# A change to a kernel

A Trainium2 kernel in Tile for eight cores. Each change is traced through the code before it is run; then its result is given, and at the end why.

## The inputs

From the reference program:

~~~python
D_MODEL = 1024
BATCH = 1
SEQ = 512
DEPTH = 1
N_MEM = 256
RMS_EPS = 1e-6
GN_EPS = 1e-5
ATT_HEADS = 8
ATT_HEAD_DIM = 64
ATT_WIDTH = ATT_HEADS * ATT_HEAD_DIM
ROT_DIM = ATT_HEAD_DIM // 4
ROPE_THETA = 500000.0
DILATED_PATTERNS = ((128, 1), (512, 4), (2048, 16))
RET_HEADS = 4
RET_HEAD_DIM = 128
RET_WIDTH = RET_HEADS * RET_HEAD_DIM
RET_CHUNK = 128
RET_ROPE_THETA = 10000.0
MIX_WIDTH = ATT_WIDTH + RET_WIDTH
IN_PROJ_WIDTH = 3 * ATT_WIDTH + 4 * RET_WIDTH
XATT_HEADS = 4
XATT_HEAD_DIM = D_MODEL // XATT_HEADS
FFN_HIDDEN = -(-(8 * D_MODEL) // (3 * 256)) * 256
kernel_name = "hymba_dilated_retention_hybrid_layer"
_drawn_inputs = setup_float32
def setup_float32(seed: int = 0) -> dict:
    key = jax.random.key(0)
    ks = jax.random.split(key, 20)
    def w(k, shape, fan_in):
        return jax.random.normal(k, shape, jnp.float32) * (fan_in ** -0.5)
    def gain(k, n):
        return 1.0 + 0.05 * jax.random.normal(k, (DEPTH, n), jnp.float32)
    return {
        "x": jax.random.normal(ks[0], (BATCH, SEQ, D_MODEL), jnp.float32),
        "mem": jax.random.normal(ks[1], (BATCH, N_MEM, D_MODEL), jnp.float32),
        "pre_mix_g": gain(ks[2], D_MODEL),
        "post_mix_g": gain(ks[3], D_MODEL),
        "w_in": w(ks[4], (DEPTH, D_MODEL, IN_PROJ_WIDTH), D_MODEL),
        "attn_gn_g": gain(ks[5], ATT_WIDTH),
        "ret_gn_g": gain(ks[6], RET_WIDTH),
        "w_out": w(ks[7], (DEPTH, MIX_WIDTH, D_MODEL), MIX_WIDTH),
        "pre_mem_g": gain(ks[8], D_MODEL),
        "post_mem_g": gain(ks[9], D_MODEL),
        "mem_norm_g": gain(ks[10], D_MODEL),
        "w_q_mem": w(ks[11], (DEPTH, D_MODEL, D_MODEL), D_MODEL),
        "w_kv_mem": w(ks[12], (DEPTH, D_MODEL, 2 * D_MODEL), D_MODEL),
        "w_o_mem": w(ks[13], (DEPTH, D_MODEL, D_MODEL), D_MODEL),
        "pre_ffn_g": gain(ks[14], D_MODEL),
        "post_ffn_g": gain(ks[15], D_MODEL),
        "w_gate_up": w(ks[16], (DEPTH, D_MODEL, 2 * FFN_HIDDEN), D_MODEL),
        "w_down": w(ks[17], (DEPTH, FFN_HIDDEN, D_MODEL), FFN_HIDDEN),
    }
def setup_float32(seed=0):
    import zlib
    import numpy as np
    out = dict(_drawn_inputs(seed))
    spreads = {}
    factors = {'ret_gn_g': 2.731}
    for name, (base, spread) in spreads.items():
        noise = np.random.default_rng([zlib.crc32(name.encode()), seed]).standard_normal(out[name].shape)
        drawn = base * np.exp(spread * noise) if base else spread * noise
        out[name] = __import__('jax').numpy.asarray(drawn.astype(out[name].dtype))
    for name, factor in factors.items():
        out[name] = (out[name] * factor).astype(out[name].dtype)
    return out
def setup_inputs():
    return {k: jnp.asarray(v).astype(jnp.bfloat16) for k, v in setup_float32(0).items()}
~~~

## The kernel

This version passes the check below. Parts that the changes do not touch are left out, as marked.

~~~python
import math
import ml_dtypes
import numpy as np
import concourse.bass as bass
from concourse import mybir
F32 = mybir.dt.float32
BF = mybir.dt.bfloat16
AF = mybir.ActivationFunctionType
OP = mybir.AluOpType
AX = mybir.AxisListType
GROUPS = [list(range(8))]
def input_shard_spec():
    return {"w_down": (None, ("core_a", "core_b", "hbm"), None)}
def _tables():
    p = np.arange(128)
    pos = (np.arange(4)[None, :] * 128 + p[:, None]).astype(np.float64)
    ident = np.eye(128)
    causal = (p[None, :] >= p[:, None]).astype(np.float64)
    inv = 10000.0 ** (-(np.arange(0, 128, 2) / 128.0))
    ang = pos[:, :, None] * inv
    cosr = np.cos(ang).reshape(128, 256)
    sinr = np.sin(ang).reshape(128, 256)
# ... lines 23 to 32 left out
    pair = np.concatenate([(p[:, None] % w) == (p[None, :] % w) for w in (64, 32)], 1).astype(np.float32)
    gam = np.zeros((4, 128, 8), np.float32)
# ... lines 35 to 39 left out
def kernel(tc, ins, outs):
    nc = tc.nc
    out = outs[0]
    V, S, G, T = nc.vector, nc.scalar, nc.gpsimd, nc.tensor
# ... lines 44 to 58 left out
    ET = mybir.EngineType
    with tc.sbuf_pool(name="sb", bufs=1) as sb, tc.sbuf_pool(name="wk", bufs=2) as wk, tc.psum_pool(name="ps", bufs=1) as ps:
        def B(i, shape, dt=F32):
            return ps.tile(shape, dt, tag=f"b{i}", name=f"b{i}")
        yA = sb.tile([128, 8, 64], BF, name="yA")
        GA = sb.tile([128, 8, 8, 128], BF, name="GA")
        VOA = sb.tile([128, 8, 1024], BF, name="VOA")
        hA = [sb.tile([128, 4, 8, 64], BF, name=f"hA{i}") for i in range(2)]
        RA = sb.tile([128, 8, 64], F32, name="RA")
        pA = [sb.tile([128, 8, 256], BF, name=f"pA{i}") for i in range(2)]
        oA = [sb.tile([128, 8, 256], BF, name=f"oA{i}") for i in range(2)]
        every = [yA, GA, VOA, hA[0], hA[1], RA, pA[0], pA[1], oA[0], oA[1]]
        with tc.collective(replica_groups=GROUPS, shared_outs=[e[:] for e in every], sems=len(every)) as cc, tc.manual_schedule(engines={ET.PE, ET.Pool, ET.Activation, ET.DVE}):
            def send(i, src, **kw):
                inc = cc.remote_dma_broadcast_einops(every[i][:], src, remote_sem=cc.sems[i], **kw)
                cc.wait_inc(cc.sems[i], inc, acquire=[every[i][:]])
            grow = sb.tile([128, 128], BF, name="grow")
            grow2 = sb.tile([128, 128], BF, name="grow2")
            V.memset(grow[:], 0.0)
            V.memset(grow2[:], 0.0)
            nhalf = sb.tile([128, 8], F32, name="nhalf")
            V.memset(nhalf[:], -0.5)
            ones1 = sb.tile([1, 64], BF, name="ones1")
            V.memset(ones1[:], 1.0)
            warm = sb.tile([128, 512], BF, name="warm")
            V.memset(warm[:], 0.0)
            ident = sb.tile([128, 128], BF, name="ident")
            S.dma_start(out=ident[:], in_=ident_d[:, :])
            S.dma_start(out=grow[0:8, :], in_=ins["pre_mix_g"][0, :].rearrange("(k p) -> k p", p=128))
            x_sb = sb.tile([128, 4, 1024], BF, tag="a8", name="x_sb")
# ... lines 89 to 92 left out
            watt = sb.tile([128, 8, 192], BF, tag="d3", name="watt")
            for j in range(3):
                dma(out=watt[:, :, j * 64:(j + 1) * 64], in_=win[:, :, j, bass.ds(c64, 64)])
            bfa = sb.tile([128, 256], BF, name="bfa")
# ... lines 97 to 99 left out
            wret = sb.tile([128, 8, 448], BF, tag="c7", name="wret")
            def load_wret(kc):
                ks = slice(kc * 4, kc * 4 + 4)
                dma(out=wret[:, ks, 0:128], in_=win[:, ks, 3, bass.ds(c128, 128)])
                dma(out=wret[:, ks, 128:256], in_=win[:, ks, 4, bass.ds(c128, 128)])
                dma(out=wret[:, ks, 256:320], in_=win[:, ks, 5, bass.ds(c64, 64)])
                dma(out=wret[:, ks, 320:384], in_=win[:, ks, 5, bass.ds(oth64, 64)])
                dma(out=wret[:, ks, 384:448], in_=win[:, ks, 6, bass.ds(c64, 64)])
            load_wret(0)
            amask = sb.tile([128, 512], F32, name="amask")
            dma(out=amask[:], in_=amask_d[:, :])
            load_wret(1)
            mem = sb.tile([128, 1024], BF, tag="e2", name="mem")
            dma(out=mem[:], in_=ins["mem"][0, bass.ds((pid % 2) * 128, 128), :])
            bfb = sb.tile([128, 640], BF, name="bfb")
# ... lines 115 to 118 left out
            gam = sb.tile([128, 8], F32, name="gam")
# ... lines 120 to 124 left out
            wkv = sb.tile([128, 8, 512], BF, tag="a8", name="wkv")
# ... lines 126 to 130 left out
            wq = sb.tile([128, 8, 256], BF, name="wq")
# ... lines 132 to 135 left out
            wo = sb.tile([128, 2, 1024], BF, name="wo")
# ... lines 137 to 139 left out
            xown = sb.tile([128, 512], BF, name="xown")
            for n in range(2):
                dma(out=xown[n * 64:(n + 1) * 64, :], in_=ins["x"][0, bass.ds(c64, 64), n * 512:(n + 1) * 512])
            pair = sb.tile([128, 256], F32, name="pair")
            dma(out=pair[:], in_=pair_d[:, :])
            prow = sb.tile([1, 3, 1024], BF, name="prow")
            for i, nme in enumerate(["post_mix_g", "post_mem_g", "post_ffn_g"]):
                dma(out=prow[:, i, :], in_=ins[nme][0:1, :])
            wout = sb.tile([128, 8, 1024], BF, name="wout")
# ... lines 149 to 151 left out
            def rsq(ssum, n, eps, name, w=1):
                v = sb.tile([128, w], F32, name=name + "v")
                r = sb.tile([128, w], F32, name=name)
                V.tensor_scalar(v[:], ssum, 1.0 / n, eps, OP.mult, OP.add)
                G.tensor_tensor(r[:], v[:], nhalf[:, 0:w], OP.pow)
                return r, v
            def fill(n, bank):
                wps = B(bank, [128, 512])
                for _ in range(n):
                    T.matmul(wps[:], warm[:, 0:128], warm[:], start=True, stop=True)
            def gk(i, w):
                return gcol[:, i * 8:(i + 1) * 8].unsqueeze(2).to_broadcast([128, 8, w])
            fill(6, 5)
            gcol = sb.tile([128, 40], F32, name="gcol")
            ss1 = sb.tile([128, 4], F32, name="ss1")
            rstd1 = sb.tile([128, 4], F32, name="rstd1")
            xT = sb.tile([128, 8, 512], BF, tag="b8", name="xT")
            attP = [B(i, [128, 2, 256]) for i in range(2)]
            retP = [B(2 + i, [128, 512]) for i in range(3)]
            def att_proj(t):
                for k in range(8):
                    T.matmul(attP[t // 2][:, t % 2, 0:192], xT[:, k, t * 128:(t + 1) * 128], watt[:, k, :], start=(k == 0), stop=(k == 7))
            def ret_proj(t, kc):
                for k in range(kc * 4, kc * 4 + 4):
                    T.matmul(retP[t][:, 0:448], xT[:, k, t * 128:(t + 1) * 128], wret[:, k, :], start=(k == 0), stop=(k == 7))
            gps = B(3, [128, 8], BF)
            T.transpose(gps[:], grow[0:8, :], ident[0:8, 0:8])
            V.tensor_copy(gcol[:, 0:8], gps[:])
            for t in range(4):
                junk = wk.tile([128, 1024], BF, tag="junk", name="junk")
# ... lines 182 to 188 left out
                else:
                    xp = B((6, 4, 6, 7)[t], [128, 8, 128], BF)
                    for k in range(8):
                        T.transpose(xp[:, k, :], x_sb[:, t, k * 128:(k + 1) * 128], ident[:])
                    V.tensor_tensor(xT[:, :, t * 128:(t + 1) * 128], xp[:], gk(0, 128), OP.mult)
                if t < 3:
                    fill(2, 5)
                sv = wk.tile([128, 1], F32, name="sv")
                G.tensor_scalar(sv[:], ss1[:, t:t + 1], 1.0 / 1024, 1e-6, OP.mult, OP.add)
                G.tensor_tensor(rstd1[:, t:t + 1], sv[:], nhalf[:, 0:1], OP.pow)
            retP.append(B(5, [128, 512]))
            aqkv = sb.tile([128, 4, 192], BF, name="aqkv")
            for tp in range(2):
                for t in (tp * 2, tp * 2 + 1):
                    att_proj(t)
                for t in (tp * 2, tp * 2 + 1):
                    S.activation(aqkv[:, t, :], attP[tp][:, t % 2, 0:192], AF.Copy, scale=rstd1[:, t:t + 1])
            ret_proj(0, 0)
            qk8 = aqkv[:, :, 0:128].rearrange("p t (j f) -> p t j f", j=2)
            ta = wk.tile([128, 4, 2, 16], F32, name="ta")
            tb = wk.tile([128, 4, 2, 16], F32, name="tb")
            V.tensor_tensor(ta[:], qk8[:, :, :, 0:16], acos, OP.mult)
            V.tensor_tensor(tb[:, :, :, 0:8], qk8[:, :, :, 8:16], asin[:, :, :, 0:8], OP.mult)
            V.tensor_tensor(tb[:, :, :, 8:16], qk8[:, :, :, 0:8], asin[:, :, :, 8:16], OP.mult)
            V.tensor_tensor(qk8[:, :, :, 0:16], ta[:], tb[:], OP.add)
            aTp = B(6, [128, 4, 128], BF)
            for t in range(4):
                T.transpose(aTp[:, t, :], aqkv[:, t, 0:128], ident[:])
            ret_proj(1, 0)
            aqT = sb.tile([64, 512], BF, name="aqT")
            akT = sb.tile([64, 512], BF, name="akT")
            V.tensor_copy(aqT[:], aTp[0:64].rearrange("p t f -> p (t f)"))
            S.copy(akT[:], aTp[64:128].rearrange("p t f -> p (t f)"))
            y_sb = sb.tile([128, 4, 128], BF, name="y_sb")
            amx = sb.tile([128, 4], F32, name="amx")
            anb = sb.tile([128, 4], F32, name="anb")
            al = sb.tile([128, 4], F32, name="al")
            aO = B(7, [128, 4, 64])
            ape, apT = {}, {}
            def att_s(t):
                n = (t + 1) * 128
                asp = B(t % 2, [128, 512])
                T.matmul(asp[:, 0:n], aqT[:, t * 128:(t + 1) * 128], akT[:, 0:n], start=True, stop=True)
                sm = wk.tile([128, 512], F32, tag="sm", name="sm")
                V.tensor_tensor_reduce(sm[:, 0:n], asp[:, 0:n], amask[:, 512 - n:512], 1.0, -3e38, OP.add, OP.max, amx[:, t:t + 1])
                V.tensor_scalar(anb[:, t:t + 1], amx[:, t:t + 1], -0.125, None, OP.mult)
                ape[t] = wk.tile([128, 512], BF, name=f"pe{t % 2}")
                S.activation(ape[t][:, 0:n], sm[:, 0:n], AF.Exp, bias=anb[:, t:t + 1], scale=0.125, accum_out=al[:, t:t + 1])
            def att_t(t0):
                n = 2 * t0 + 3
                pTp = B(6, [128, 7, 128], BF)
                pT = wk.tile([128, 7, 128], BF, name="pT")
                i = 0
                for t in (t0, t0 + 1):
                    for J in range(t + 1):
                        T.transpose(pTp[:, i, :], ape[t][:, J * 128:(J + 1) * 128], ident[:])
                        apT[t, J] = pT[:, i, :]
                        i += 1
                V.tensor_copy(pT[:, 0:n], pTp[:, 0:n])
            def att_o(t):
                for J in range(t + 1):
                    T.matmul(aO[:, t, :], apT[t, J], aqkv[:, J, 128:192], start=(J == 0), stop=(J == t))
            rsb = sb.tile([128, 4, 448], BF, name="rsb")
            rrot = sb.tile([128, 4, 2, 128], BF, name="rrot")
            rc = [wk.tile([128, 2, 2, 2, 64], BF, name="rc") for _ in range(2)]
            rs = [wk.tile([128, 2, 2, 2, 64], BF, name="rs") for _ in range(2)]
            def ret_ev(t):
                S.activation(rsb[:, t, :], retP[t][:, 0:448], AF.Copy, scale=rstd1[:, t:t + 1])
            def ret_rope(tp):
                t0 = tp * 2
                q4 = rsb[:, t0:t0 + 2, 0:256].rearrange("p t (a f) -> p t a f", a=4)
                cb = cosr[:, t0:t0 + 2, :].unsqueeze(2).to_broadcast([128, 2, 4, 64])
                sbc = sinr[:, t0:t0 + 2, :].unsqueeze(2).to_broadcast([128, 2, 4, 64])
                V.tensor_tensor(rc[tp][:].rearrange("p t j h f -> p t (j h) f"), q4, cb, OP.mult)
                V.tensor_tensor(rs[tp][:].rearrange("p t j h f -> p t (j h) f"), q4, sbc, OP.mult)
                rc4 = rc[tp][:].rearrange("p t j h f -> p (t j) h f")
                rs4 = rs[tp][:].rearrange("p t j h f -> p (t j) h f")
                ro = rrot[:, t0:t0 + 2].rearrange("p t j (h f) -> p (t j) h f", h=2)
                V.tensor_tensor(ro[:, :, 0, :], rc4[:, :, 0, :], rs4[:, :, 1, :], OP.subtract)
                V.tensor_tensor(ro[:, :, 1, :], rc4[:, :, 1, :], rs4[:, :, 0, :], OP.add)
            ssm = sb.tile([128, 1], F32, name="ssm")
            memn = sb.tile([128, 1024], BF, tag="f2", name="memn")
            att_s(0)
            att_s(1)
            ret_proj(2, 0)
            att_s(2)
            ret_proj(3, 0)
            att_s(3)
            ret_proj(0, 1)
            junk = wk.tile([128, 1024], BF, tag="junk", name="junk")
            S.activation(junk[:], mem[:], AF.Square, accum_out=ssm[:])
            vm = sb.tile([128, 1], F32, name="vm")
            rstm = sb.tile([128, 1], F32, name="rstm")
            G.tensor_scalar(vm[:], ssm[:], 1.0 / 1024, 1e-6, OP.mult, OP.add)
            G.tensor_tensor(rstm[:], vm[:], nhalf[:, 0:1], OP.pow)
            ret_ev(0)
            ret_proj(1, 1)
            ret_ev(1)
            att_t(0)
            ret_proj(2, 1)
            ret_ev(2)
            ret_rope(0)
            V.tensor_scalar(memn[:], mem[:], rstm[:], None, OP.mult)
            ret_proj(3, 1)
            ret_ev(3)
            rT = [B(2 + j, [128, 4, 128], BF) for j in range(2)]
            def ret_t(tp):
                for t in (tp * 2, tp * 2 + 1):
                    for j in range(2):
                        T.transpose(rT[j][:, t, :], rrot[:, t, j, :], ident[:])
            ret_t(0)
            att_o(0)
            att_o(1)
            mTp = B(1, [128, 8, 128], BF)
            for k in range(8):
                T.transpose(mTp[:, k, :], memn[:, k * 128:(k + 1) * 128], ident[:])
            ret_rope(1)
            att_t(2)
            ret_t(1)
            rqT = sb.tile([128, 512], BF, name="rqT")
            rkT = sb.tile([128, 512], BF, name="rkT")
            V.tensor_copy(rqT[:], rT[0][:].rearrange("p t f -> p (t f)"))
            S.copy(rkT[:], rT[1][:].rearrange("p t f -> p (t f)"))
            att_o(2)
            att_o(3)
            gps2 = B(4, [128, 64], BF)
            T.transpose(gps2[:, 0:25], grow2[0:25, :], ident[0:25, 0:25])
            V.tensor_copy(gcol[:, 8:33], gps2[:, 0:25])
            rO = B(0, [128, 4, 128])
            rST = sb.tile([128, 4, 512], BF, name="rST")
            for J, bk in enumerate((4, 5, 2, 3)):
                sp = B(bk, [128, 512])
                n = 512 - 128 * J
                T.matmul(sp[:, 0:n], rkT[:, J * 128:(J + 1) * 128], rqT[:, J * 128:512], start=True, stop=True)
                V.scalar_tensor_tensor(rST[:, J, J * 128:(J + 1) * 128], sp[:, 0:128], gam[:, 4 + J:5 + J], causal, OP.mult, OP.mult)
                if J < 3:
                    S.activation(rST[:, J, (J + 1) * 128:512], sp[:, 128:n], AF.Copy, scale=gam[:, 4 + J:5 + J])
            memT = sb.tile([128, 8, 128], BF, name="memT")
            V.tensor_tensor(memT[:, 0:4], mTp[:, 0:4], gcol[:, 8:12].unsqueeze(2).to_broadcast([128, 4, 128]), OP.mult)
            asq = wk.tile([128, 4, 64], F32, name="asq")
            S.activation(asq[:], aO[:], AF.Square)
            rth = sb.tile([128, 4, 64], F32, name="rth")
            S.activation(rth[:], rsb[:, :, 384:448], AF.Tanh, scale=0.5)
            wqT = sb.tile([128, 2, 1024], BF, name="wqT")
            wp = [B((4, 5)[d], [128, 8, 128], BF) for d in range(2)]
            def wq_t(d):
                for k in range(8):
                    T.transpose(wp[d][:, k, :], wq[:, k, d * 128:(d + 1) * 128], ident[:])
                for hh in range(2):
                    S.copy(wqT[:, d, hh * 512:(hh + 1) * 512], wp[d][:, hh * 4:hh * 4 + 4, :].rearrange("p k f -> p (k f)"))
            for t in range(4):
                for J in range(t + 1):
                    T.matmul(rO[:, t, :], rST[:, J, t * 128:(t + 1) * 128], rsb[:, J, 256:384], start=(J == 0), stop=(J == t))
            ass = sb.tile([128, 4], F32, name="ass")
            V.tensor_reduce(ass[:], asq[:], AX.X, OP.add)
            al2 = sb.tile([128, 4], F32, name="al2")
            V.scalar_tensor_tensor(al2[:], al[:], 1e-6, al[:], OP.mult, OP.mult)
            av = sb.tile([128, 4], F32, name="av")
            V.scalar_tensor_tensor(av[:], ass[:], 1.0 / 64, al2[:], OP.mult, OP.add)
            ars = sb.tile([128, 4], F32, name="ars")
            G.tensor_tensor(ars[:], av[:], nhalf[:, 0:4], OP.pow)
            wq_t(0)
            wq_t(1)
            rst = sb.tile([128, 4, 6], F32, name="rst")
            rmv = sb.tile([128, 4, 2], F32, name="rmv")
            rve = sb.tile([128, 4], F32, name="rve")
            rrs = sb.tile([128, 4], F32, name="rrs")
            rn = sb.tile([128, 4, 64], F32, name="rn")
            rgs = sb.tile([128, 4, 64], F32, name="rgs")
            for t in range(4):
                V.bn_stats(rst[:, t, :], rO[:, t, :])
            for t in range(4):
                V.bn_aggr(rmv[:, t, :], rst[:, t, :])
            V.scalar_tensor_tensor(rve[:], rmv[:, :, 1], 4.0, gam[:, 0:4], OP.mult, OP.add)
            G.tensor_tensor(rrs[:], rve[:], nhalf[:, 0:4], OP.pow)
            V.tensor_tensor(memT[:, 4:8], mTp[:, 4:8], gcol[:, 12:16].unsqueeze(2).to_broadcast([128, 4, 128]), OP.mult)
            V.scalar_tensor_tensor(rgs[:], rth[:], 1.0, rsb[:, :, 384:448], OP.add, OP.mult)
            for t in range(4):
                V.scalar_tensor_tensor(rn[:, t, :], rO[:, t, 0:64], rmv[:, t, 0:1], rgs[:, t, :], OP.subtract, OP.mult)
            V.tensor_tensor(y_sb[:, :, 64:128], rn[:], rrs[:].unsqueeze(2).to_broadcast([128, 4, 64]), OP.mult)
            V.tensor_tensor(y_sb[:, :, 0:64], aO[:], ars[:].unsqueeze(2).to_broadcast([128, 4, 64]), OP.mult)
            kvp = B(6, [128, 4, 128])
            kvT = sb.tile([128, 4, 128], BF, name="kvT")
            def kv_mm(d):
                for k in range(8):
                    T.matmul(kvp[:, d, :], wkv[:, k, d * 128:(d + 1) * 128], memT[:, k, :], start=(k == 0), stop=(k == 7))
            kv_mm(0)
            kv_mm(1)
# ... lines 377 to 379 left out
            yT = sb.tile([128, 512], BF, name="yT")
# ... lines 381 to 385 left out
            Gm = sb.tile([128, 8, 128], BF, tag="e2", name="Gm")
            gp = [B((4, 5)[hh], [128, 4, 128]) for hh in range(2)]
            for hh in range(2):
                for k in range(4):
                    kk = hh * 4 + k
                    for d in range(2):
                        T.matmul(gp[hh][:, k, :], wqT[:, d, kk * 128:(kk + 1) * 128], kvT[:, d, :], start=(d == 0), stop=(d == 1))
                V.tensor_tensor(Gm[:, hh * 4:hh * 4 + 4, :], gp[hh][:], gcol[:, 16 + hh * 4:20 + hh * 4].unsqueeze(2).to_broadcast([128, 4, 128]), OP.mult)
            send(1, Gm[:], repeat="R p k m -> S p k R m")
            VOm = sb.tile([128, 1024], BF, tag="f2", name="VOm")
            for hh in range(2):
                vp = B((0, 3)[hh], [128, 512])
                for d in range(2):
                    T.matmul(vp[:], kvT[:, 2 + d, :], wo[:, d, hh * 512:(hh + 1) * 512], start=(d == 0), stop=(d == 1))
                S.copy(VOm[:, hh * 512:(hh + 1) * 512], vp[:])
            send(2, VOm[:], repeat="R p c -> S p R c")
            def square_sum(src, w=256):
                jk = wk.tile([128, w], BF, name=f"jk{w}")
                s1 = wk.tile([128, 1], F32, name="s1")
                S.activation(jk[:], src, AF.Square, accum_out=s1[:])
                return s1
            def pair_sum(parts, bank, pr=0):
                tot = B(bank, [128, 1])
                for i, s1 in enumerate(parts):
                    T.matmul(tot[:], pair[:, pr * 128:(pr + 1) * 128], s1[:], start=(i == 0), stop=(i == len(parts) - 1))
                return tot
            def row_mm(banks, groups, lhs, rhs):
                ya = [B(b, [128, 256]) for b in banks]
                for g in groups:
                    for ch in range(2):
                        for r in g:
                            for n in range(2):
                                T.matmul(ya[ch][n * 64:(n + 1) * 64, :], lhs(r), rhs(r, n * 512 + ch * 256), start=(r == groups[0][0]), stop=(r == groups[-1][-1]))
                return ya
            def post_add(ya, i, res, nm):
                tmp = wk.tile([128, 512], F32, tag="sm", name="ptmp")
                xn = sb.tile([128, 512], BF, name=nm)
                sq = [square_sum(ya[0][:])]
                V.tensor_tensor(tmp[:, 0:256], ya[0][:], gpost[:, i, 0:256], OP.mult)
                sq.append(square_sum(ya[1][:]))
                fill(2, 5)
                tot = pair_sum(sq, 6)
                fill(6, 5)
                rs_, _ = rsq(tot[:], 1024, 1e-6, nm + "r")
                V.tensor_tensor(tmp[:, 256:512], ya[1][:], gpost[:, i, 256:512], OP.mult)
                for ch in range(2):
                    V.scalar_tensor_tensor(xn[:, ch * 256:(ch + 1) * 256], tmp[:, ch * 256:(ch + 1) * 256], rs_[:], res[:, ch * 256:(ch + 1) * 256], OP.mult, OP.add)
                return xn
            gpost = sb.tile([128, 2, 512], BF, name="gpost")
            gpostq = sb.tile([128, 256], BF, name="gpostq")
# ... lines 436 to 446 left out
            wgu = sb.tile([128, 8, 2, 352], BF, name="wgu")
# ... lines 448 to 454 left out
            x1T = sb.tile([128, 4, 2, 64], BF, name="x1T")
# ... lines 456 to 472 left out
            r2s = sb.tile([128, 1], F32, name="r2s")
            V.tensor_scalar(r2s[:], r2[:], 1.0 / 16, None, OP.mult)
            fill(6, 5)
            cmx = sb.tile([128, 2], F32, name="cmx")
            cnb = sb.tile([128, 2], F32, name="cnb")
            cl = sb.tile([128, 2], F32, name="cl")
            crl = sb.tile([128, 2], F32, name="crl")
            cp = sb.tile([128, 2, 256], BF, name="cp")
            cT = sb.tile([128, 4, 2, 64], BF, name="cT")
# ... lines 482 to 485 left out
            for h in range(2):
# ... lines 487 to 492 left out
                if h == 0:
                    fill(2, 5)
            ya = row_mm((2, 7), [[0, 4, 1, 5], [2, 6, 3, 7]], lambda r: cT[:, r % 4, r // 4, :], lambda r, c: VOA[:, r, c:c + 256])
            x2 = post_add(ya, 1, x1, "x2")
            hT = [sb.tile([128, 2, 2, 64], BF, name=f"hT{i}") for i in range(2)]
            g3 = gcol[:, 24:32].rearrange("p (n c) -> p c n", n=2)
            sq = []
            for i in range(2):
                hTp = B((4, 1)[i], [128, 2, 2, 64], BF)
                for c in range(2):
                    cc_ = i * 2 + c
                    T.transpose(hTp[:, c].rearrange("p n f -> p (n f)"), x2[:, cc_ * 128:(cc_ + 1) * 128], ident[:])
                V.tensor_tensor(hT[i][:], hTp[:], g3[:, i * 2:i * 2 + 2, :].unsqueeze(3).to_broadcast([128, 2, 2, 64]), OP.mult)
                send(3 + i, hT[i][:].rearrange("p c n f -> p (c n) f"), repeat="R p k f -> S p k R f")
                sq.append(square_sum(x2[:, i * 256:(i + 1) * 256]))
            fill(2, 7)
            tot = pair_sum(sq, 6)
            r3, _ = rsq(tot[:], 1024, 1e-6, "r3")
            fill(4, 7)
            Rp = B(1, [128, 64])
            T.matmul(Rp[:], r3[0:64, :].to_broadcast([64, 128]), pair[0:64, 0:64], start=True, stop=True)
            Rm = sb.tile([128, 64], F32, name="Rm")
            V.tensor_copy(Rm[:], Rp[:])
            send(5, Rm[:], repeat="R p f -> S p R f")
            x2q = [sb.tile([128, 256], BF, name=f"x2q{i}") for i in range(2)]
            for hf in range(2):
                for q in range(4):
                    dma(out=x2q[hf][q * 32:(q + 1) * 32, :], in_=x2[(q // 2) * 64 + hf * 32:(q // 2) * 64 + hf * 32 + 32, (q % 2) * 256:(q % 2) * 256 + 256])
            wd = sb.tile([128, 3, 1024], BF, tag="c7", name="wd")
            V.tensor_copy(wd[0:1, 0, 0:1], hT[1][0:1, 0, 0, 0:1])
            V.tensor_copy(wd[0:1, 2, 0:1], hT[1][0:1, 0, 0, 0:1])
            dma(out=wd[:, 0:2, :], in_=ins["w_down"][0, 0:256, :].rearrange("(k p) c -> p k c", p=128))
            dma(out=wd[0:96, 2, :], in_=ins["w_down"][0, 256:352, :])
            fill(8, 7)
            RAh = RA[:].rearrange("p r (h f) -> p h r f", h=2)
            hid = sb.tile([128, 3, 2, 8, 32], BF, tag="d3", name="hid")
            gu = [[B(ht * 2 + j, [128, 8, 2, 32]) for j in range(2)] for ht in range(3)]
            def up_mm(i, ht):
                w = 128 if ht < 2 else 96
                for j in range(2):
                    for kk in range(4):
                        c, n = i * 2 + kk // 2, kk % 2
                        T.matmul(gu[ht][j][0:w].rearrange("p r h f -> p (r h f)"), wgu[:, n * 4 + c, j, ht * 128:ht * 128 + w], hA[i][:, kk].rearrange("p r f -> p (r f)"), start=(i == 0 and kk == 0), stop=(i == 1 and kk == 3))
            for ht in range(3):
                up_mm(0, ht)
            eps4 = []
            for hf in range(2):
                s1 = square_sum(x2q[hf][:], 256)
                tot = pair_sum([s1], 7, 1)
                v = sb.tile([128, 1], F32, name=f"eps4{hf}")
                V.tensor_scalar(v[:], tot[:], 4e-6 / 1024, 4e-12, OP.mult, OP.add)
                eps4.append(v)
            for ht in range(3):
                up_mm(1, ht)
                w = 128 if ht < 2 else 96
                gv, uv = [gu[ht][j][0:w].rearrange("p r h f -> p h r f") for j in range(2)]
                parts = [(0, 2)] if ht < 2 else [(0, 1), (1, 2)]
                gt = wk.tile([128, 2, 8, 32], F32, tag="junk", name="gt")
                th = wk.tile([128, 2, 8, 32], F32, tag="sm", name="th")
                gw = wk.tile([128, 2, 8, 32], F32, name="gw")
# ... lines 553 to 559 left out
            part_ = sb.tile([128, 2, 8, 256], BF, tag="b8", name="part")
            part = [part_[:, i] for i in range(2)]
            for hf in range(2):
                for sp_ in range(4):
                    dp = B(((6, 7, 0, 1), (2, 3, 4, 5))[hf][sp_], [128, 2, 256])
                    for s2 in range(2):
                        s_ = sp_ * 2 + s2
                        for ht in range(3):
                            w = 128 if ht < 2 else 96
                            for q in range(4):
                                T.matmul(dp[q * 32:(q + 1) * 32, s2, :], hid[0:w, ht, hf, s_, :], wd[0:w, ht, q * 256:(q + 1) * 256], start=(ht == 0), stop=(ht == 2), tile_position=(0, q * 32))
                    (S.copy if sp_ % 2 == 0 else V.tensor_copy)(part[hf][:, sp_ * 2:sp_ * 2 + 2, :], dp[:])
                send(6 + hf, part[hf], rearrange="R p S f -> S p R f")
            for hf in range(2):
                y4 = B(6 + hf, [128, 256])
                for r in range(8):
                    T.matmul(y4[:], ident[:], pA[hf][:, r, :], start=(r == 0), stop=(r == 7))
                s1 = square_sum(y4[:], 256)
                tot = pair_sum([s1], hf, 1)
                r4, _ = rsq(tot[:], 1024, eps4[hf][:], f"r4{hf}")
                tmp = wk.tile([128, 256], F32, tag="sm", name="tmp4")
                V.tensor_tensor(tmp[:], y4[:], gpostq[:], OP.mult)
                x3 = sb.tile([128, 256], BF, name=f"x3{hf}")
                V.scalar_tensor_tensor(x3[:], tmp[:], r4[:], x2q[hf][:], OP.mult, OP.add)
                send(8 + hf, x3[:], repeat="R p f -> S p R f")
                for q in range(4):
                    dma(out=out[0, :, q * 256:(q + 1) * 256].rearrange("(r h p) f -> h p r f", h=2, p=32)[hf], in_=oA[hf][q * 32:(q + 1) * 32, :, :])
~~~

## The check

Each version is built for the chip and then run in the instruction-level simulator with its race detector on. The run must end, and the outputs must be finite and agree with the reference within bounds. A version can fail by a data race, a semaphore race, a deadlock, NaN or inf, wrong values, a read of memory that it has not written, or a refusal by the build. The simulator fills memory that was never written with NaN and refuses most reads of bytes that still belong to an earlier tile. Tile gives a tile its slot at its first write; tiles of one tag take their slots in the order in which the code first writes them, while other ready work may be reordered; a deadlock over slots is found when the kernel is built. The race detector takes semaphore waits and drains, with what follows from them, as order. Queue order serves between TensorE's matmuls and transposes, except in the row-tile case below; on another engine it does not order a compute instruction's write after an earlier compute instruction's read, whatever the distance. It also counts as data races, when nothing orders them, two engines on one PSUM bank and 32-partition quadrant, reads included; two matmuls from different row tiles of one tiling mode into one bank and quadrant; and two Pool instructions in which different Q7 cores both read or both write the same 16 partitions, the cores being counted from each operand's start partition. A wait on an engine's compute instruction covers its earlier compute instructions. Most reads of SBUF or PSUM bytes last written under another tensor's name are refused, padding included.

## Change 1, to the kernel above

~~~diff
--- before.py
+++ after.py
@@ -63,11 +63,11 @@
         yA = sb.tile([128, 8, 64], BF, name="yA")
         GA = sb.tile([128, 8, 8, 128], BF, name="GA")
         VOA = sb.tile([128, 8, 1024], BF, name="VOA")
-        hA = [sb.tile([128, 4, 8, 64], BF, name=f"hA{i}") for i in range(2)]
+        hA = [sb.tile([128, 2, 8, 64], BF, name=f"hA{i}") for i in range(4)]
         RA = sb.tile([128, 8, 64], F32, name="RA")
         pA = [sb.tile([128, 8, 256], BF, name=f"pA{i}") for i in range(2)]
         oA = [sb.tile([128, 8, 256], BF, name=f"oA{i}") for i in range(2)]
-        every = [yA, GA, VOA, hA[0], hA[1], RA, pA[0], pA[1], oA[0], oA[1]]
+        every = [yA, GA, VOA, *hA, RA, *pA, *oA]
         with tc.collective(replica_groups=GROUPS, shared_outs=[e[:] for e in every], sems=len(every)) as cc, tc.manual_schedule(engines={ET.PE, ET.Pool, ET.Activation, ET.DVE}):
             def send(i, src, **kw):
                 inc = cc.remote_dma_broadcast_einops(every[i][:], src, remote_sem=cc.sems[i], **kw)
@@ -171,9 +171,10 @@
             def att_proj(t):
                 for k in range(8):
                     T.matmul(attP[t // 2][:, t % 2, 0:192], xT[:, k, t * 128:(t + 1) * 128], watt[:, k, :], start=(k == 0), stop=(k == 7))
-            def ret_proj(t, kc):
-                for k in range(kc * 4, kc * 4 + 4):
+            def ret_proj(t, ks):
+                for k in ks:
                     T.matmul(retP[t][:, 0:448], xT[:, k, t * 128:(t + 1) * 128], wret[:, k, :], start=(k == 0), stop=(k == 7))
+            c0, c1 = range(4), range(4, 8)
             gps = B(3, [128, 8], BF)
             T.transpose(gps[:], grow[0:8, :], ident[0:8, 0:8])
             V.tensor_copy(gcol[:, 0:8], gps[:])
@@ -191,7 +192,7 @@
                     for k in range(8):
                         T.transpose(xp[:, k, :], x_sb[:, t, k * 128:(k + 1) * 128], ident[:])
                     V.tensor_tensor(xT[:, :, t * 128:(t + 1) * 128], xp[:], gk(0, 128), OP.mult)
-                if t < 3:
+                if t in (1, 2):
                     fill(2, 5)
                 sv = wk.tile([128, 1], F32, name="sv")
                 G.tensor_scalar(sv[:], ss1[:, t:t + 1], 1.0 / 1024, 1e-6, OP.mult, OP.add)
@@ -203,7 +204,8 @@
                     att_proj(t)
                 for t in (tp * 2, tp * 2 + 1):
                     S.activation(aqkv[:, t, :], attP[tp][:, t % 2, 0:192], AF.Copy, scale=rstd1[:, t:t + 1])
-            ret_proj(0, 0)
+            ret_proj(0, c0)
+            ret_proj(1, c0)
             qk8 = aqkv[:, :, 0:128].rearrange("p t (j f) -> p t j f", j=2)
             ta = wk.tile([128, 4, 2, 16], F32, name="ta")
             tb = wk.tile([128, 4, 2, 16], F32, name="tb")
@@ -214,7 +216,8 @@
             aTp = B(6, [128, 4, 128], BF)
             for t in range(4):
                 T.transpose(aTp[:, t, :], aqkv[:, t, 0:128], ident[:])
-            ret_proj(1, 0)
+            ret_proj(2, c0)
+            ret_proj(3, range(2))
             aqT = sb.tile([64, 512], BF, name="aqT")
             akT = sb.tile([64, 512], BF, name="akT")
             V.tensor_copy(aqT[:], aTp[0:64].rearrange("p t f -> p (t f)"))
@@ -236,7 +239,7 @@
                 S.activation(ape[t][:, 0:n], sm[:, 0:n], AF.Exp, bias=anb[:, t:t + 1], scale=0.125, accum_out=al[:, t:t + 1])
             def att_t(t0):
                 n = 2 * t0 + 3
-                pTp = B(6, [128, 7, 128], BF)
+                pTp = B(6 if t0 == 0 else 1, [128, 7, 128], BF)
                 pT = wk.tile([128, 7, 128], BF, name="pT")
                 i = 0
                 for t in (t0, t0 + 1):
@@ -244,6 +247,9 @@
                         T.transpose(pTp[:, i, :], ape[t][:, J * 128:(J + 1) * 128], ident[:])
                         apT[t, J] = pT[:, i, :]
                         i += 1
+                apT[t0] = (pT, pTp, n)
+            def att_tc(t0):
+                pT, pTp, n = apT[t0]
                 V.tensor_copy(pT[:, 0:n], pTp[:, 0:n])
             def att_o(t):
                 for J in range(t + 1):
@@ -270,65 +276,34 @@
             memn = sb.tile([128, 1024], BF, tag="f2", name="memn")
             att_s(0)
             att_s(1)
-            ret_proj(2, 0)
+            ret_proj(3, range(2, 4))
             att_s(2)
-            ret_proj(3, 0)
-            att_s(3)
-            ret_proj(0, 1)
             junk = wk.tile([128, 1024], BF, tag="junk", name="junk")
             S.activation(junk[:], mem[:], AF.Square, accum_out=ssm[:])
             vm = sb.tile([128, 1], F32, name="vm")
             rstm = sb.tile([128, 1], F32, name="rstm")
             G.tensor_scalar(vm[:], ssm[:], 1.0 / 1024, 1e-6, OP.mult, OP.add)
             G.tensor_tensor(rstm[:], vm[:], nhalf[:, 0:1], OP.pow)
+            ret_proj(0, c1)
+            att_s(3)
+            ret_proj(1, c1)
             ret_ev(0)
-            ret_proj(1, 1)
+            att_t(0)
+            att_tc(0)
             ret_ev(1)
-            att_t(0)
-            ret_proj(2, 1)
+            ret_proj(2, c1)
             ret_ev(2)
+            V.tensor_scalar(memn[:], mem[:], rstm[:], None, OP.mult)
             ret_rope(0)
-            V.tensor_scalar(memn[:], mem[:], rstm[:], None, OP.mult)
-            ret_proj(3, 1)
+            ret_proj(3, c1)
             ret_ev(3)
+            rth = sb.tile([128, 4, 64], F32, name="rth")
+            S.activation(rth[:], rsb[:, :, 384:448], AF.Tanh, scale=0.5)
             rT = [B(2 + j, [128, 4, 128], BF) for j in range(2)]
             def ret_t(tp):
                 for t in (tp * 2, tp * 2 + 1):
                     for j in range(2):
                         T.transpose(rT[j][:, t, :], rrot[:, t, j, :], ident[:])
-            ret_t(0)
-            att_o(0)
-            att_o(1)
-            mTp = B(1, [128, 8, 128], BF)
-            for k in range(8):
-                T.transpose(mTp[:, k, :], memn[:, k * 128:(k + 1) * 128], ident[:])
-            ret_rope(1)
-            att_t(2)
-            ret_t(1)
-            rqT = sb.tile([128, 512], BF, name="rqT")
-            rkT = sb.tile([128, 512], BF, name="rkT")
-            V.tensor_copy(rqT[:], rT[0][:].rearrange("p t f -> p (t f)"))
-            S.copy(rkT[:], rT[1][:].rearrange("p t f -> p (t f)"))
-            att_o(2)
-            att_o(3)
-            gps2 = B(4, [128, 64], BF)
-            T.transpose(gps2[:, 0:25], grow2[0:25, :], ident[0:25, 0:25])
-            V.tensor_copy(gcol[:, 8:33], gps2[:, 0:25])
-            rO = B(0, [128, 4, 128])
-            rST = sb.tile([128, 4, 512], BF, name="rST")
-            for J, bk in enumerate((4, 5, 2, 3)):
-                sp = B(bk, [128, 512])
-                n = 512 - 128 * J
-                T.matmul(sp[:, 0:n], rkT[:, J * 128:(J + 1) * 128], rqT[:, J * 128:512], start=True, stop=True)
-                V.scalar_tensor_tensor(rST[:, J, J * 128:(J + 1) * 128], sp[:, 0:128], gam[:, 4 + J:5 + J], causal, OP.mult, OP.mult)
-                if J < 3:
-                    S.activation(rST[:, J, (J + 1) * 128:512], sp[:, 128:n], AF.Copy, scale=gam[:, 4 + J:5 + J])
-            memT = sb.tile([128, 8, 128], BF, name="memT")
-            V.tensor_tensor(memT[:, 0:4], mTp[:, 0:4], gcol[:, 8:12].unsqueeze(2).to_broadcast([128, 4, 128]), OP.mult)
-            asq = wk.tile([128, 4, 64], F32, name="asq")
-            S.activation(asq[:], aO[:], AF.Square)
-            rth = sb.tile([128, 4, 64], F32, name="rth")
-            S.activation(rth[:], rsb[:, :, 384:448], AF.Tanh, scale=0.5)
             wqT = sb.tile([128, 2, 1024], BF, name="wqT")
             wp = [B((4, 5)[d], [128, 8, 128], BF) for d in range(2)]
             def wq_t(d):
@@ -336,6 +311,44 @@
                     T.transpose(wp[d][:, k, :], wq[:, k, d * 128:(d + 1) * 128], ident[:])
                 for hh in range(2):
                     S.copy(wqT[:, d, hh * 512:(hh + 1) * 512], wp[d][:, hh * 4:hh * 4 + 4, :].rearrange("p k f -> p (k f)"))
+            ret_t(0)
+            mTp = B(0, [128, 8, 128], BF)
+            for k in range(8):
+                T.transpose(mTp[:, k, :], memn[:, k * 128:(k + 1) * 128], ident[:])
+            att_o(0)
+            att_o(1)
+            wq_t(0)
+            ret_rope(1)
+            gps2 = B(6, [128, 64], BF)
+            T.transpose(gps2[:, 0:25], grow2[0:25, :], ident[0:25, 0:25])
+            V.tensor_copy(gcol[:, 8:33], gps2[:, 0:25])
+            ret_t(1)
+            att_t(2)
+            rqT = sb.tile([128, 512], BF, name="rqT")
+            rkT = sb.tile([128, 512], BF, name="rkT")
+            V.tensor_copy(rqT[:], rT[0][:].rearrange("p t f -> p (t f)"))
+            S.copy(rkT[:], rT[1][:].rearrange("p t f -> p (t f)"))
+            rgs = sb.tile([128, 4, 64], F32, name="rgs")
+            G.tensor_tensor(rgs[:], rth[:], rsb[:, :, 384:448], OP.mult)
+            G.tensor_tensor(rgs[:], rgs[:], rsb[:, :, 384:448], OP.add)
+            att_tc(2)
+            rO = B(1, [128, 4, 128])
+            rST = sb.tile([128, 4, 512], BF, name="rST")
+            for J, bk in enumerate((4, 6, 2, 3)):
+                sp = B(bk, [128, 512])
+                n = 512 - 128 * J
+                T.matmul(sp[:, 0:n], rkT[:, J * 128:(J + 1) * 128], rqT[:, J * 128:512], start=True, stop=True)
+                if J == 0:
+                    att_o(2)
+                    att_o(3)
+                    asq = wk.tile([128, 4, 64], F32, name="asq")
+                V.scalar_tensor_tensor(rST[:, J, J * 128:(J + 1) * 128], sp[:, 0:128], gam[:, 4 + J:5 + J], causal, OP.mult, OP.mult)
+                if J < 3:
+                    S.activation(rST[:, J, (J + 1) * 128:512], sp[:, 128:n], AF.Copy, scale=gam[:, 4 + J:5 + J])
+                if J == 1:
+                    S.activation(asq[:], aO[:], AF.Square)
+            memT = sb.tile([128, 8, 128], BF, name="memT")
+            V.tensor_tensor(memT[:, 0:4], mTp[:, 0:4], gcol[:, 8:12].unsqueeze(2).to_broadcast([128, 4, 128]), OP.mult)
             for t in range(4):
                 for J in range(t + 1):
                     T.matmul(rO[:, t, :], rST[:, J, t * 128:(t + 1) * 128], rsb[:, J, 256:384], start=(J == 0), stop=(J == t))
@@ -347,27 +360,27 @@
             V.scalar_tensor_tensor(av[:], ass[:], 1.0 / 64, al2[:], OP.mult, OP.add)
             ars = sb.tile([128, 4], F32, name="ars")
             G.tensor_tensor(ars[:], av[:], nhalf[:, 0:4], OP.pow)
-            wq_t(0)
             wq_t(1)
             rst = sb.tile([128, 4, 6], F32, name="rst")
             rmv = sb.tile([128, 4, 2], F32, name="rmv")
             rve = sb.tile([128, 4], F32, name="rve")
             rrs = sb.tile([128, 4], F32, name="rrs")
             rn = sb.tile([128, 4, 64], F32, name="rn")
-            rgs = sb.tile([128, 4, 64], F32, name="rgs")
-            for t in range(4):
-                V.bn_stats(rst[:, t, :], rO[:, t, :])
-            for t in range(4):
-                V.bn_aggr(rmv[:, t, :], rst[:, t, :])
-            V.scalar_tensor_tensor(rve[:], rmv[:, :, 1], 4.0, gam[:, 0:4], OP.mult, OP.add)
-            G.tensor_tensor(rrs[:], rve[:], nhalf[:, 0:4], OP.pow)
-            V.tensor_tensor(memT[:, 4:8], mTp[:, 4:8], gcol[:, 12:16].unsqueeze(2).to_broadcast([128, 4, 128]), OP.mult)
-            V.scalar_tensor_tensor(rgs[:], rth[:], 1.0, rsb[:, :, 384:448], OP.add, OP.mult)
+            for tp in range(2):
+                t0 = tp * 2
+                for t in (t0, t0 + 1):
+                    V.bn_stats(rst[:, t, :], rO[:, t, :])
+                for t in (t0, t0 + 1):
+                    V.bn_aggr(rmv[:, t, :], rst[:, t, :])
+                V.scalar_tensor_tensor(rve[:, t0:t0 + 2], rmv[:, t0:t0 + 2, 1], 4.0, gam[:, t0:t0 + 2], OP.mult, OP.add)
+                G.tensor_tensor(rrs[:, t0:t0 + 2], rve[:, t0:t0 + 2], nhalf[:, 0:2], OP.pow)
             for t in range(4):
                 V.scalar_tensor_tensor(rn[:, t, :], rO[:, t, 0:64], rmv[:, t, 0:1], rgs[:, t, :], OP.subtract, OP.mult)
             V.tensor_tensor(y_sb[:, :, 64:128], rn[:], rrs[:].unsqueeze(2).to_broadcast([128, 4, 64]), OP.mult)
             V.tensor_tensor(y_sb[:, :, 0:64], aO[:], ars[:].unsqueeze(2).to_broadcast([128, 4, 64]), OP.mult)
-            kvp = B(6, [128, 4, 128])
+            for k in range(4, 8):
+                S.activation(memT[:, k, :], mTp[:, k, :], AF.Copy, scale=gcol[:, 8 + k:9 + k])
+            kvp = B(3, [128, 4, 128])
             kvT = sb.tile([128, 4, 128], BF, name="kvT")
             def kv_mm(d):
                 for k in range(8):
@@ -394,7 +407,7 @@
             send(1, Gm[:], repeat="R p k m -> S p k R m")
             VOm = sb.tile([128, 1024], BF, tag="f2", name="VOm")
             for hh in range(2):
-                vp = B((0, 3)[hh], [128, 512])
+                vp = B((0, 6)[hh], [128, 512])
                 for d in range(2):
                     T.matmul(vp[:], kvT[:, 2 + d, :], wo[:, d, hh * 512:(hh + 1) * 512], start=(d == 0), stop=(d == 1))
                 S.copy(VOm[:, hh * 512:(hh + 1) * 512], vp[:])
@@ -494,17 +507,15 @@
                     fill(2, 5)
             ya = row_mm((2, 7), [[0, 4, 1, 5], [2, 6, 3, 7]], lambda r: cT[:, r % 4, r // 4, :], lambda r, c: VOA[:, r, c:c + 256])
             x2 = post_add(ya, 1, x1, "x2")
-            hT = [sb.tile([128, 2, 2, 64], BF, name=f"hT{i}") for i in range(2)]
-            g3 = gcol[:, 24:32].rearrange("p (n c) -> p c n", n=2)
+            hT = [sb.tile([128, 2, 64], BF, name=f"hT{i}") for i in range(4)]
             sq = []
-            for i in range(2):
-                hTp = B((4, 1)[i], [128, 2, 2, 64], BF)
-                for c in range(2):
-                    cc_ = i * 2 + c
-                    T.transpose(hTp[:, c].rearrange("p n f -> p (n f)"), x2[:, cc_ * 128:(cc_ + 1) * 128], ident[:])
-                V.tensor_tensor(hT[i][:], hTp[:], g3[:, i * 2:i * 2 + 2, :].unsqueeze(3).to_broadcast([128, 2, 2, 64]), OP.mult)
-                send(3 + i, hT[i][:].rearrange("p c n f -> p (c n) f"), repeat="R p k f -> S p k R f")
-                sq.append(square_sum(x2[:, i * 256:(i + 1) * 256]))
+            for c in range(4):
+                hTp = B((4, 1, 0, 3)[c], [128, 2, 64], BF)
+                T.transpose(hTp[:].rearrange("p n f -> p (n f)"), x2[:, c * 128:(c + 1) * 128], ident[:])
+                V.tensor_tensor(hT[c][:], hTp[:], gcol[:, 24 + c:32:4].unsqueeze(2).to_broadcast([128, 2, 64]), OP.mult)
+                send(3 + c, hT[c][:], repeat="R p n f -> S p n R f")
+                if c % 2:
+                    sq.append(square_sum(x2[:, (c - 1) * 128:(c + 1) * 128]))
             fill(2, 7)
             tot = pair_sum(sq, 6)
             r3, _ = rsq(tot[:], 1024, 1e-6, "r3")
@@ -513,37 +524,37 @@
             T.matmul(Rp[:], r3[0:64, :].to_broadcast([64, 128]), pair[0:64, 0:64], start=True, stop=True)
             Rm = sb.tile([128, 64], F32, name="Rm")
             V.tensor_copy(Rm[:], Rp[:])
-            send(5, Rm[:], repeat="R p f -> S p R f")
+            send(7, Rm[:], repeat="R p f -> S p R f")
             x2q = [sb.tile([128, 256], BF, name=f"x2q{i}") for i in range(2)]
             for hf in range(2):
                 for q in range(4):
                     dma(out=x2q[hf][q * 32:(q + 1) * 32, :], in_=x2[(q // 2) * 64 + hf * 32:(q // 2) * 64 + hf * 32 + 32, (q % 2) * 256:(q % 2) * 256 + 256])
             wd = sb.tile([128, 3, 1024], BF, tag="c7", name="wd")
-            V.tensor_copy(wd[0:1, 0, 0:1], hT[1][0:1, 0, 0, 0:1])
-            V.tensor_copy(wd[0:1, 2, 0:1], hT[1][0:1, 0, 0, 0:1])
+            V.tensor_copy(wd[0:1, 0, 0:1], hT[3][0:1, 0, 0:1])
+            V.tensor_copy(wd[0:1, 2, 0:1], hT[3][0:1, 0, 0:1])
             dma(out=wd[:, 0:2, :], in_=ins["w_down"][0, 0:256, :].rearrange("(k p) c -> p k c", p=128))
             dma(out=wd[0:96, 2, :], in_=ins["w_down"][0, 256:352, :])
-            fill(8, 7)
+            fill(2, 7)
             RAh = RA[:].rearrange("p r (h f) -> p h r f", h=2)
             hid = sb.tile([128, 3, 2, 8, 32], BF, tag="d3", name="hid")
             gu = [[B(ht * 2 + j, [128, 8, 2, 32]) for j in range(2)] for ht in range(3)]
-            def up_mm(i, ht):
+            def up_mm(cs, ht):
                 w = 128 if ht < 2 else 96
                 for j in range(2):
-                    for kk in range(4):
-                        c, n = i * 2 + kk // 2, kk % 2
-                        T.matmul(gu[ht][j][0:w].rearrange("p r h f -> p (r h f)"), wgu[:, n * 4 + c, j, ht * 128:ht * 128 + w], hA[i][:, kk].rearrange("p r f -> p (r f)"), start=(i == 0 and kk == 0), stop=(i == 1 and kk == 3))
-            for ht in range(3):
-                up_mm(0, ht)
-            eps4 = []
+                    for c in cs:
+                        for n in range(2):
+                            T.matmul(gu[ht][j][0:w].rearrange("p r h f -> p (r h f)"), wgu[:, n * 4 + c, j, ht * 128:ht * 128 + w], hA[c][:, n].rearrange("p r f -> p (r f)"), start=(c == 0 and n == 0), stop=(c == 3 and n == 1))
+            for c in range(2):
+                for ht in range(3):
+                    up_mm((c,), ht)
+            tot = B(7, [128, 2])
+            eps4 = sb.tile([128, 2], F32, name="eps4")
             for hf in range(2):
                 s1 = square_sum(x2q[hf][:], 256)
-                tot = pair_sum([s1], 7, 1)
-                v = sb.tile([128, 1], F32, name=f"eps4{hf}")
-                V.tensor_scalar(v[:], tot[:], 4e-6 / 1024, 4e-12, OP.mult, OP.add)
-                eps4.append(v)
+                T.matmul(tot[:, hf:hf + 1], pair[:, 128:256], s1[:], start=True, stop=True)
+            V.tensor_scalar(eps4[:], tot[:], 4e-6 / 1024, 4e-12, OP.mult, OP.add)
             for ht in range(3):
-                up_mm(1, ht)
+                up_mm((2, 3), ht)
                 w = 128 if ht < 2 else 96
                 gv, uv = [gu[ht][j][0:w].rearrange("p r h f -> p h r f") for j in range(2)]
                 parts = [(0, 2)] if ht < 2 else [(0, 1), (1, 2)]
@@ -569,18 +580,18 @@
                             for q in range(4):
                                 T.matmul(dp[q * 32:(q + 1) * 32, s2, :], hid[0:w, ht, hf, s_, :], wd[0:w, ht, q * 256:(q + 1) * 256], start=(ht == 0), stop=(ht == 2), tile_position=(0, q * 32))
                     (S.copy if sp_ % 2 == 0 else V.tensor_copy)(part[hf][:, sp_ * 2:sp_ * 2 + 2, :], dp[:])
-                send(6 + hf, part[hf], rearrange="R p S f -> S p R f")
+                send(8 + hf, part[hf], rearrange="R p S f -> S p R f")
             for hf in range(2):
                 y4 = B(6 + hf, [128, 256])
                 for r in range(8):
                     T.matmul(y4[:], ident[:], pA[hf][:, r, :], start=(r == 0), stop=(r == 7))
                 s1 = square_sum(y4[:], 256)
                 tot = pair_sum([s1], hf, 1)
-                r4, _ = rsq(tot[:], 1024, eps4[hf][:], f"r4{hf}")
+                r4, _ = rsq(tot[:], 1024, eps4[:, hf:hf + 1], f"r4{hf}")
                 tmp = wk.tile([128, 256], F32, tag="sm", name="tmp4")
                 V.tensor_tensor(tmp[:], y4[:], gpostq[:], OP.mult)
                 x3 = sb.tile([128, 256], BF, name=f"x3{hf}")
                 V.scalar_tensor_tensor(x3[:], tmp[:], r4[:], x2q[hf][:], OP.mult, OP.add)
-                send(8 + hf, x3[:], repeat="R p f -> S p R f")
+                send(10 + hf, x3[:], repeat="R p f -> S p R f")
                 for q in range(4):
                     dma(out=out[0, :, q * 256:(q + 1) * 256].rearrange("(r h p) f -> h p r f", h=2, p=32)[hf], in_=oA[hf][q * 32:(q + 1) * 32, :, :])
~~~

### Trace

1. The diff in order.
- `hA`: two `[128,4,8,64]` tiles become four `[128,2,8,64]`; `every` is rebuilt.
- `ret_proj` takes a range; `c0`, `c1` are new; the warm fill of t=0 goes.
- Retention projections are reordered over `retP` (b2 to b5).
- `att_t` is split into transposes and `att_tc`; the second `pTp` moves from b6 to b1.
- The middle is reordered: `mTp` b1 to b0, `rO` b0 to b1, `gps2` b4 to b6, `sp` J=1 b5 to b6; `wq_t(0)` is earlier; `rgs` goes to Pool.
- Group norm runs in pairs; `memT[4:8]` goes to ScalarE; `kvp` b6 to b3; second `vp` b3 to b6.
- `hT` becomes four tiles, `hTp` in b4, b1, b0, b3, with four sends.
- Later send indices shift; `up_mm` takes column chunks; `eps4` becomes one tile, its sums in one b7 tile; `fill(8,7)` becomes `fill(2,7)`.

2. Shared indices. `every` is yA 0, GA 1, VOA 2, hA 3 to 6, RA 7, pA 8 and 9, oA 10 and 11: twelve entries, and `sems=len(every)` gives twelve semaphores. The sends use `3 + c` (3..6), 7, `8 + hf` and `10 + hf`. Could two sends meet on one semaphore? Each printed index is used once; `send(0` lies in left-out lines and yA keeps index 0. `send` uses `every[i]` and `cc.sems[i]` together, so destination and wait stay paired.

3. Projection order. For t=3: `range(2)` gives k=0,1 with start at 0, `range(2, 4)` gives 2,3, `c1` gives 4..7 with stop at 7. For t=0,1,2: `c0` then `c1`. Each k occurs once, ascending. `ret_ev(t)` follows `ret_proj(t, c1)` for every t. Does another start fall in these banks in between? The fills into b5 precede `retP.append(B(5, ...))` and its first write; `xp` of t=1 in b4 is read by VectorE before `retP[2]` is written. The Trainium skill says a start clears bits over the whole bank and quadrants written; each open group is alone in its bank.

4. Bank tenancy, first half. A deadlock would need a tile's first write to come, in code, before the last access of its tag's previous tile.
- b0: `attP[0]`, asp t=0, asp t=2, then `mTp`; `att_s(2)` reads its asp well before.
- b1: `attP[1]`, asp t=1, asp t=3, then `pTp` of `att_t(2)`, copied by `att_tc(2)`, then `rO`, written after the `sp` loop.
- b2 and b3: `retP`, `rT` after `ret_ev(0)` and `ret_ev(1)`, `sp` J=2 and 3 after the `rqT`, `rkT` copies.
- b4: `retP[2]`, then `wp[0]` in `wq_t(0)` after `ret_ev(2)`, its two `S.copy` reads, then `sp` J=0.
- b5: `retP[3]`, then `wp[1]` in `wq_t(1)`. `wp[1]` is named early but gets its slot at the first write, after `ret_ev(3)`.
- b6: `aTp`, `pTp` of t0=0 with `att_tc(0)` directly after, `gps2` with its copy, `sp` J=1.
- b7: `xp` of t=3, then `aO`.
All references point backwards in code, so no slot cycle appears.

5. Bank tenancy, second half. `kvp` in b3 follows the V read of `sp` J=3. Part of its life is in left-out lines, as is the bank of the `yT` transposes; nothing printed puts another tile into b3 there, since `vp` moved to b6. `vp` hh=0 in b0 follows the last `mTp` read, the ScalarE loop before `kvp`. The four `hTp` are each read by the next V instruction before `Rp` (b1) and `gu` (b0 to b5) come.

6. Attention split. `apT[t0]` uses integer keys and `apT[t, J]` tuples, so nothing collides. `pT` slices are taken before the copy, but they are only access patterns; `att_tc(0)` precedes `att_o(0)` and `att_tc(2)` precedes `att_o(2)`. For t0=2, n=7, i runs 0..6, 1792 bytes of the 2 KiB bank. Two `pT` fit two buffers. `asq` is created at J=0 and written at J=1, after `att_o(3)`, so `aO` is complete.

7. Moved readers. `memn` is written before the `mTp` transposes; `rrot` 0,1 before `ret_t(0)`, and 2,3 by `ret_rope(1)` before `ret_t(1)`. `rth` reads all of `rsb` columns 384:448 after `ret_ev(3)`. `gcol[:, 8:33]` is written before `memT` reads 8:16. The loads of `grow2` and `wq` are left out; the places of `wq`'s lines precede the change.

8. Pool `rgs`. First rth·g, then rgs + g: equal to (rth + 1)·g, as before. All operands are SBUF at partition 0, so the Trainium skill's ban on GpSimd in PSUM is not met. Are the two Pool instructions ordered? The second reads what the first wrote; each core works on its own 16 partitions and Tile records this dependency, as it does the VectorE read in `rn`. Different cores never touch one group of partitions here.

9. ScalarE `memT`. k=4..7 uses `gcol[:, 8 + k]`, columns 12..15, the same gains. bf16 PSUM reads are legal, output is SBUF, and the scale is `[128,1]` F32. VectorE reads `mTp[0:4]` and ScalarE `mTp[4:8]` in one bank and quadrant: a collision? Tile's bank tracking serializes same-bank accesses of two engines within a tensor, reads included, so the pair is ordered.

10. Pairs of norm: `rve[:, 0:2]` then `2:4`, from `rmv[:, t0:t0+2, 1]` and `gam` likewise; `nhalf[:, 0:2]` is constant -0.5. All four `rrs` columns are filled before `y_sb`.

11. Feed-forward input. `gcol[:, 24 + c:32:4]` gives 24,28 for c=0 and 27,31 for c=3: the old n·4+c. `hT[c]` `[128,2,64]` broadcasts into `[128,2,8,64]` as p n R f. `up_mm`: c=0 for three ht, c=1 for three, then (2,3). Start is only at c=0,n=0 and stop only at c=3,n=1; weights `n * 4 + c` match `hA[c][:, n]`. The six `gu` tiles have separate banks. `hT[3][0:1, 0, 0:1]` is `[1,1]`, matching `wd`.

12. `eps4`. Two complete matmuls, columns 0 and 1 of b7, each with start: the second clears bits, not data, and column 0 has no later accumulation. VectorE reads after both. `s1` has two buffers for two uses. `eps4[:, hf:hf + 1]` is `[128,1]`. `square_sum` for c=1 and c=3 covers 0:256 and 256:512.

13. Space: hA and hT keep their byte totals, and `eps4` replaces two smaller tiles, so growth is negligible.

14. Nothing found stands. The riskiest new access is the shared reading of `mTp` in b0 by VectorE and ScalarE, closed by bank-level dependencies; second is `kvp` in b3 beside left-out lines, where the printed move of `vp` to b6 is consistent. The forecast is a pass.

Verdict before the run: it passes the check (chance of passing: 86 in 100).

### Result

The version passed the check.

## Why change 1 passed

A near version was refused by the build:

~~~text
ValueError: I-491: Engine Pool is invalid for TensorScalarPtr instruction. Must be DVE. A scalar_tensor_tensor runs only on the Vector engine (DVE), and the compiler refuses the program. Use nc.vector.scalar_tensor_tensor
~~~

From that version to this one:

~~~diff
--- before.py
+++ after.py
@@ -330,5 +330,6 @@
             S.copy(rkT[:], rT[1][:].rearrange("p t f -> p (t f)"))
             rgs = sb.tile([128, 4, 64], F32, name="rgs")
-            G.scalar_tensor_tensor(rgs[:], rth[:], 1.0, rsb[:, :, 384:448], OP.add, OP.mult)
+            G.tensor_tensor(rgs[:], rth[:], rsb[:, :, 384:448], OP.mult)
+            G.tensor_tensor(rgs[:], rgs[:], rsb[:, :, 384:448], OP.add)
             att_tc(2)
             rO = B(1, [128, 4, 128])
~~~

The gate product `rgs` moves from VectorE to Pool, and that is where the change was easiest to break. The former line was one `V.scalar_tensor_tensor(rgs[:], rth[:], 1.0, rsb[:, :, 384:448], OP.add, OP.mult)`. Carried over to Pool unchanged, as in the near version, it is refused: the message says "Engine Pool is invalid for TensorScalarPtr instruction. Must be DVE". That rule comes from the message.

The version here writes `G.tensor_tensor(rgs[:], rth[:], rsb[:, :, 384:448], OP.mult)` and then `G.tensor_tensor(rgs[:], rgs[:], rsb[:, :, 384:448], OP.add)`. Those two lines are the whole difference. The kernel already used `G.tensor_tensor` with `OP.pow`, and the pass shows that the instruction is accepted on Pool with `OP.mult` and `OP.add` on these operands too. The sum rth·g + g equals (rth + 1)·g, and all operands are SBUF tiles over the full 128 partitions from partition 0, so no Q7 core meets another's partitions. `rn` reads `rgs` later on VectorE, a dependency that Tile tracks.

The bank moves hold as well: `mTp` in b0, `pTp` then `rO` in b1 and `kvp` in b3 each follow the printed reads of the earlier tenant.

On a chip. No chip run of this version is shown, and a pass in the simulator leaves that open.

The trace in hindsight. The forecast was right. Step 8 decides it: it treats the `rgs` pair's arithmetic, memories, partitions and order, though it does not state that the fused form is barred from Pool. Step 9 closes the `mTp` sharing by Tile's same-bank tracking. Step 4 leaves out `gps`, the first tenant of b3, but its copy to `gcol` comes before `retP[1]` is written. Steps 2, 5 and 7 rested partly on left-out lines; the result settles the doubts about `kvp` in b3, `grow2` and `wq` for the simulator.

To carry over. When a fused VectorE instruction such as `scalar_tensor_tensor` is moved to Pool, check that Pool accepts that instruction, and if it is split into `tensor_tensor` steps, that the algebra, memories and partitions still agree.
